# Rescheduling of the GLA output normalisation and rounding, the start-up squares and some constant and load definitions in the two-layer trunk kernel

A Trainium2 kernel in raw Bass, reviewed for correctness before it was run.

## The reference

~~~python
import math
import jax, jax.numpy as jnp
from jax import lax
import numpy as np
D_MODEL = 2048
BATCH = 1
SEQ = 256
DEPTH = 2
CHUNK = 64
Q_BLOCK = 128
MLA_HEADS = 8
Q_LORA = 512
KV_LORA = 256
NOPE_DIM = 128
ROPE_DIM = 64
QK_HEAD = NOPE_DIM + ROPE_DIM
MLA_V_DIM = 128
MLA_WIDTH = MLA_HEADS * MLA_V_DIM
ROPE_BASE = 10000.0
GLA_HEADS = 4
GLA_DK = 128
GLA_DV = 256
GLA_K_WIDTH = GLA_HEADS * GLA_DK
GLA_WIDTH = GLA_HEADS * GLA_DV
GATE_RANK = 16
GATE_TAU = 16.0
MIX_WIDTH = MLA_WIDTH + GLA_WIDTH
IN_SPLITS = (Q_LORA, KV_LORA, ROPE_DIM, GLA_K_WIDTH, GLA_K_WIDTH, GLA_WIDTH, GATE_RANK, GLA_WIDTH)
IN_DIM = sum(IN_SPLITS)
D_FF = 5632
CONV_W = 3
NORM_EPS = 1e-6
kernel_name = "hybrid_mla_gla_convffn_trunk"
def rms_norm(x, gain):
    x32 = x.astype(jnp.float32)
    y = x32 * lax.rsqrt(jnp.mean(x32 * x32, axis=-1, keepdims=True) + NORM_EPS)
    return (y * gain.astype(jnp.float32)).astype(x.dtype)
def split_cols(z, sizes):
    outs, start = [], 0
    for s in sizes:
        outs.append(z[..., start:start + s])
        start += s
    return outs
def apply_rope(x, cos, sin):
    x1, x2 = x[..., :ROPE_DIM // 2], x[..., ROPE_DIM // 2:]
    return jnp.concatenate([x1 * cos - x2 * sin, x2 * cos + x1 * sin], axis=-1)
def block_causal_attention(q, k, v):
    B, H, S, Dq = q.shape
    nb = S // Q_BLOCK
    scale = 1.0 / math.sqrt(Dq)
    qb = q.reshape(B, H, nb, Q_BLOCK, Dq).transpose(2, 0, 1, 3, 4)
    key_chunk = jnp.arange(S) // CHUNK
    def one_block(args):
        q_blk, b = args
        q_chunk = (b * Q_BLOCK + jnp.arange(Q_BLOCK)) // CHUNK
        s = jnp.einsum('bhqd,bhkd->bhqk', q_blk, k).astype(jnp.float32) * scale
        mask = key_chunk[None, :] <= q_chunk[:, None]
        s = jnp.where(mask[None, None], s, jnp.float32(-1e30))
        p = jax.nn.softmax(s, axis=-1)
        return jnp.einsum('bhqk,bhkd->bhqd', p.astype(v.dtype), v)
    out = lax.map(one_block, (qb, jnp.arange(nb)))
    return out.transpose(1, 2, 0, 3, 4).reshape(B, H, S, v.shape[-1])
def mla_mixer(z_cq, z_ckv, z_kr, cos, sin, cq_norm, w_uq, ckv_norm, w_ukv, q_norm, k_norm):
    B, S, _ = z_cq.shape
    q = (rms_norm(z_cq, cq_norm) @ w_uq).reshape(B, S, MLA_HEADS, QK_HEAD)
    kv = (rms_norm(z_ckv, ckv_norm) @ w_ukv).reshape(B, S, MLA_HEADS, NOPE_DIM + MLA_V_DIM)
    k_nope, v = kv[..., :NOPE_DIM], kv[..., NOPE_DIM:]
    k_rope = jnp.broadcast_to(z_kr[:, :, None, :], (B, S, MLA_HEADS, ROPE_DIM))
    k = jnp.concatenate([k_nope, k_rope], axis=-1)
    q = rms_norm(q, q_norm)
    k = rms_norm(k, k_norm)
    q = jnp.concatenate([q[..., :NOPE_DIM], apply_rope(q[..., NOPE_DIM:], cos, sin)], axis=-1)
    k = jnp.concatenate([k[..., :NOPE_DIM], apply_rope(k[..., NOPE_DIM:], cos, sin)], axis=-1)
    out = block_causal_attention(q.transpose(0, 2, 1, 3), k.transpose(0, 2, 1, 3), v.transpose(0, 2, 1, 3))
    return out.transpose(0, 2, 1, 3).reshape(B, S, MLA_WIDTH)
def gla_mixer(z_q, z_k, z_v, z_a, z_g, w_gate, b_gate, out_norm):
    B, S, _ = z_q.shape
    N = S // CHUNK
    def heads(t, d):
        return t.reshape(B, N, CHUNK, GLA_HEADS, d).transpose(0, 3, 1, 2, 4)
    q = heads(z_q, GLA_DK) * (GLA_DK ** -0.5)
    k = heads(z_k, GLA_DK)
    v = heads(z_v, GLA_DV)
    log_a = jax.nn.log_sigmoid((z_a @ w_gate + b_gate).astype(jnp.float32)) / GATE_TAU
    log_a = heads(log_a, GLA_DK)
    bcum = jnp.cumsum(log_a, axis=3)
    bend = bcum[:, :, :, -1:, :]
    k_dec = (k.astype(jnp.float32) * jnp.exp(bend - bcum)).astype(k.dtype)
    u = jnp.einsum('bhncd,bhnce->nbhde', k_dec, v)
    decay = jnp.exp(bend[:, :, :, 0, :]).transpose(2, 0, 1, 3)
    qn = q.transpose(2, 0, 1, 3, 4)
    def step(state, xs):
        u_c, d_c, q_c = xs
        state = state * d_c[..., None] + u_c.astype(jnp.float32)
        o = jnp.einsum('bhcd,bhde->bhce', q_c.astype(jnp.float32), state)
        return state, o
    init = jnp.zeros((B, GLA_HEADS, GLA_DK, GLA_DV), jnp.float32)
    _, o = lax.scan(step, init, (u, decay, qn))
    o = o.transpose(1, 0, 3, 2, 4).reshape(B, S, GLA_HEADS, GLA_DV).astype(z_v.dtype)
    o = rms_norm(o, out_norm).reshape(B, S, GLA_WIDTH)
    return o * jax.nn.silu(z_g)
def causal_dwconv(u, w, b):
    S = u.shape[1]
    up = jnp.pad(u, ((0, 0), (CONV_W - 1, 0), (0, 0)))
    y = b
    for j in range(CONV_W):
        y = y + up[:, j:j + S, :] * w[j]
    return y
def setup_inputs(seed: int = 0) -> dict:
    key = jax.random.key(seed)
    ks = jax.random.split(key, 24)
    L = DEPTH
    def nrm(k, shape, fan_in):
        return jax.random.normal(k, shape, jnp.float32) * (fan_in ** -0.5)
    def gain(k, shape):
        return 1.0 + 0.02 * jax.random.normal(k, shape, jnp.float32)
    x = jax.random.normal(ks[0], (BATCH, SEQ, D_MODEL), jnp.float32)
    positions = jnp.broadcast_to(jnp.arange(SEQ, dtype=jnp.int32), (BATCH, SEQ))
    return {
        "x": x,
        "positions": positions,
        "attn_norm": gain(ks[1], (L, D_MODEL)),
        "w_in": nrm(ks[2], (L, D_MODEL, IN_DIM), D_MODEL),
        "cq_norm": gain(ks[3], (L, Q_LORA)),
        "w_uq": nrm(ks[4], (L, Q_LORA, MLA_HEADS * QK_HEAD), Q_LORA),
        "ckv_norm": gain(ks[5], (L, KV_LORA)),
        "w_ukv": nrm(ks[6], (L, KV_LORA, MLA_HEADS * (NOPE_DIM + MLA_V_DIM)), KV_LORA),
        "q_norm": gain(ks[7], (L, QK_HEAD)),
        "k_norm": gain(ks[8], (L, QK_HEAD)),
        "w_gate": nrm(ks[9], (L, GATE_RANK, GLA_K_WIDTH), GATE_RANK),
        "b_gate": 0.1 * jax.random.normal(ks[10], (L, GLA_K_WIDTH), jnp.float32),
        "gla_out_norm": gain(ks[11], (L, GLA_DV)),
        "mla_out_norm": gain(ks[12], (L, MLA_WIDTH)),
        "w_out": nrm(ks[13], (L, MIX_WIDTH, D_MODEL), MIX_WIDTH),
        "ffn_norm": gain(ks[14], (L, D_MODEL)),
        "w_up": nrm(ks[15], (L, D_MODEL, 2 * D_FF), D_MODEL),
        "conv_w": nrm(ks[16], (L, CONV_W, 2 * D_FF), CONV_W),
        "conv_b": 0.02 * jax.random.normal(ks[17], (L, 2 * D_FF), jnp.float32),
        "w_down": nrm(ks[18], (L, D_FF, D_MODEL), D_FF),
    }
def reference(x, positions, attn_norm, w_in, cq_norm, w_uq, ckv_norm, w_ukv, q_norm, k_norm,
              w_gate, b_gate, gla_out_norm, mla_out_norm, w_out, ffn_norm, w_up, conv_w, conv_b, w_down):
    inv_freq = ROPE_BASE ** (-jnp.arange(0, ROPE_DIM, 2, dtype=jnp.float32) / ROPE_DIM)
    angle = positions.astype(jnp.float32)[..., None] * inv_freq
    cos = jnp.cos(angle)[:, :, None, :].astype(x.dtype)
    sin = jnp.sin(angle)[:, :, None, :].astype(x.dtype)
    for l in range(DEPTH):
        h = rms_norm(x, attn_norm[l])
        z = h @ w_in[l]
        z_cq, z_ckv, z_kr, z_q, z_k, z_v, z_a, z_g = split_cols(z, IN_SPLITS)
        a_out = mla_mixer(z_cq, z_ckv, z_kr, cos, sin, cq_norm[l], w_uq[l], ckv_norm[l], w_ukv[l],
                          q_norm[l], k_norm[l])
        a_out = rms_norm(a_out, mla_out_norm[l])
        g_out = gla_mixer(z_q, z_k, z_v, z_a, z_g, w_gate[l], b_gate[l], gla_out_norm[l])
        x = x + jnp.concatenate([a_out, g_out], axis=-1) @ w_out[l]
        h = rms_norm(x, ffn_norm[l])
        u = causal_dwconv(h @ w_up[l], conv_w[l], conv_b[l])
        gate, up = u[..., :D_FF], u[..., D_FF:]
        x = x + (jax.nn.silu(gate) * up) @ w_down[l]
    return x
_drawn_inputs = setup_inputs
def setup_inputs(seed=0):
    import zlib
    import numpy as np
    out = dict(_drawn_inputs(seed))
    spreads = {}
    factors = {'cq_norm': 4.569,
     'q_norm': 4.064,
     'k_norm': 4.696,
     'gla_out_norm': 5.676,
     'mla_out_norm': 3.046,
     'ffn_norm': 3.231,
     'conv_b': 3.091}
    for name, (base, spread) in spreads.items():
        noise = np.random.default_rng([zlib.crc32(name.encode()), seed]).standard_normal(out[name].shape)
        drawn = base * np.exp(spread * noise) if base else spread * noise
        out[name] = __import__('jax').numpy.asarray(drawn.astype(out[name].dtype))
    for name, factor in factors.items():
        out[name] = (out[name] * factor).astype(out[name].dtype)
    return out
~~~

## The kernel before

This version passed the check below.

Parts that the change does not touch are left out, as marked.

~~~python
from contextlib import ExitStack
import numpy as np
import concourse.bass as bass
from concourse import mybir
F32 = mybir.dt.float32
F32R = mybir.dt.float32r
I32 = mybir.dt.int32
ACT = mybir.ActivationFunctionType
ALU = mybir.AluOpType
AX_X = mybir.AxisListType.X
P = 128
T = 256
TT = T // P
D = 2048
KT = D // P
DEPTH = 2
EPS = 1e-6
NEG = -1e30
Q_LORA, KV_LORA, ROPE, NOPE, VD, HEADS = 512, 256, 64, 128, 128, 8
QK = NOPE + ROPE
GH, GDK, GDV, RANK, TAU, CHUNK = 4, 128, 256, 16, 16.0, 64
GK_W, GV_W = GH * GDK, GH * GDV
C_CQ, C_CKV = 0, Q_LORA
C_KR = C_CKV + KV_LORA
C_GQ = C_KR + ROPE
C_GK = C_GQ + GK_W
C_GV = C_GK + GK_W
C_A = C_GV + GV_W
C_G = C_A + RANK
D_FF = 5632
FT = D_FF // P
GROUP = 4
NG = FT // GROUP
CONV = 3
SLOTS = 3
WORDS = 2048
K_TOK = [0, 6, 10]
K_MISC = 4
K_FEAT = K_TOK[2] + 4
K_UKV = K_FEAT + 18
K_UQ = K_UKV + HEADS // 4
K_OUT = K_UQ + HEADS // 2
K_FFN = K_OUT + 16
GROUP_CHUNKS = 12
CHUNKS = K_FFN + NG * GROUP_CHUNKS
ROUNDS = CHUNKS // SLOTS
U_TOK = 0
U_FEAT = U_TOK + 3
U_UKV = U_FEAT + 9
U_UQ = U_UKV + 6
U_OUT = U_UQ + HEADS
U_FFN = U_OUT + 16
GROUP_UNITS = 12
UNITS = U_FFN + NG * GROUP_UNITS
PAIRS = UNITS // 2
assert DEPTH == 2
assert CHUNKS % SLOTS == 0 and UNITS % 2 == 0 and K_FFN % SLOTS == 0 and U_FFN % 2 == 0
FEAT_COLS = [C_GQ, C_GQ + 256, C_CQ, C_CQ + 256, C_CKV, C_G, C_G + 256, C_G + 512, C_G + 768]
Z_GQ, Z_CQ, Z_CKV, Z_G = 0, 4, 8, 10
H_FEAT, H_UKV, H_UQ, H_FFN = 0, 9, 13, 21
HALF_COPIES = H_FFN + NG * 4
MID_UNITS = 8 + NG * 4
ROW_LOADS = 11 + 3 * DEPTH
TWO_PI = 6.283185307179586
TURN_PARTS = (6.28125, 0.0019350051879882812, 3.01991598196686e-07)
NEARLY_PI = 3.1415925
ROUNDER = 12582912.0
ROPE_BASE = 10000.0
G_ATTN, G_FFN, G_CQ, G_CKV, G_MLA, G_GLA, G_QN, G_QR, G_KN, G_KR = 0, 16, 32, 36, 38, 46, 48, 49, 50, 51
GAINS = 52
FT2 = 2 * FT
PARAMS = GAINS + (CONV + 1) * FT2
CO_ID, CO_ONES, CO_SUF, CO_ROT, CO_IND, CO_FREQ, CO_EPS, CO_EPSQ, CO_ONE_HOT = 0, P, 2 * P, 3 * P, 4 * P, 4 * P + 2, 4 * P + 3, 4 * P + 4, 4 * P + 5
CONSTS = 4 * P + 8
class Signal:
    def __init__(self, sem, n):
        self.sem, self.n = sem, n
    def at(self, turn, count):
        return turn * self.n + count
def trunk_program(nc, t, out):
    with ExitStack() as ctx:
        def sb(name, shape, dt=F32):
            return ctx.enter_context(nc.sbuf_tensor(name, shape, dt))
        def semaphore(name):
            return ctx.enter_context(nc.semaphore(name))
        def signal(name, n):
            return Signal(semaphore(name), n)
        raw = sb("raw", [P, SLOTS, WORDS])
        hi = sb("hi", [P, SLOTS, WORDS], F32R)
        lo = sb("lo", [P, SLOTS, WORDS], F32R)
        xT = sb("xT", [P, KT, T])
        hx = sb("hx", [P, KT, 2 * T], F32R)
        mid = sb("mid", [P, 2 * GROUP, 2 * T], F32R)
        z = sb("z", [P, 18, T])
        zm = sb("zm", [P, T])
        qkn = sb("qkn", [P, 16, T])
        gv = sb("gv", [P, TT, GV_W])
        v = sb("v", [P, TT, HEADS * VD])
        half = sb("half", [P, 2, 2, T])
        sq = sb("sq", [P, 2, 2, T])
        gains = sb("gains", [P, GAINS])
        conv_p = sb("conv_p", [P, CONV + 1, 2, GROUP])
        params_all = sb("params_all", [P, DEPTH, PARAMS])
        cst = sb("cst", [P, CONSTS])
        cos = sb("cos", [P, T])
        sin = sb("sin", [P, T])
# ... lines 107 to 109 left out
        xtok = [z[:, 0:8, :].rearrange("p a b -> p (a b)"), qkn[:, 0:8, :].rearrange("p a b -> p (a b)")]
        rows = gv[:, :, :].rearrange("p a b -> p (a b)")
        gk = qkn[:, 8:12, :].rearrange("p a b -> p (a b)").rearrange("p (t c) -> p t c", t=TT)
        la = qkn[:, 12:16, :].rearrange("p a b -> p (a b)").rearrange("p (t c) -> p t c", t=TT)
        state = v[:, 0, :].rearrange("p (h e) -> p h e", h=GH)
        oT = qkn[:, 0:8, :].rearrange("p (e h) t -> p e (h t)", e=2)
        qn = gv[:, :, :].rearrange("p a b -> p (a b)").rearrange("p (h t) -> p h t", t=T)
# ... lines 117 to 131 left out
        conv_all = params_all[:, :, GAINS:PARAMS].rearrange("p l (j s f) -> p l j s f", j=CONV + 1, s=2)
        ident = cst[:, CO_ID:CO_ID + P]
        ones = cst[:, CO_ONES:CO_ONES + P]
        to_column = [cst[:, CO_ONE_HOT + 1 - i:CO_ONE_HOT + 3 - i] for i in range(2)]
        suf = cst[:, CO_SUF:CO_SUF + P]
        rot = cst[:, CO_ROT:CO_ROT + P]
        ind = cst[:, CO_IND:CO_IND + 2]
        freq = cst[:, CO_FREQ:CO_FREQ + 1]
        eps = cst[:, CO_EPS:CO_EPS + 1]
        eps_q = cst[:, CO_EPSQ:CO_EPSQ + 1]
        decay = small[:, 0:16]
        top = small[:, 16:20]
# ... lines 144 to 149 left out
        G = ctx.enter_context(nc.psum_tensor("G", [P, 4, 512], F32))
        X = ctx.enter_context(nc.psum_tensor("X", [P, 4, 512], F32))
# ... lines 152 to 155 left out
        def normed_at(j):
            order = [4, 5, 6, 0, 7, 1, 2, 3]
            return sum(3 if i >= 4 else 1 for i in order[:order.index(j) + 1])
        def gain(col):
            return gains[:, col:col + 1]
        def x_bank(s):
            return (X, G)[s // 4][:, s % 4, :]
        OUT_BY_ACT = 5
# ... lines 164 to 171 left out
        def head_parts(buf, k):
            rows = buf[:, k % SLOTS, 0:4 * 2 * QK].rearrange("p (a c) -> p a c", a=4)
            as_loaded = rows.rearrange("p a (h c) -> p a h c", h=2)
            for a, b in ((0, NOPE), (NOPE, QK)):
                used = rows[:, :, 2 * a:2 * b].rearrange("p a (h c) -> p a h c", h=2)
                yield used, as_loaded[:, :, :, a:b]
        raw_landed = [semaphore(f"raw_landed{s}") for s in range(SLOTS)]
        hi_ready = semaphore("hi_ready")
        lo_ready = semaphore("lo_ready")
        slot_free = semaphore("slot_free")
        unit_done = semaphore("unit_done")
        unit_free = semaphore("unit_free")
        half_copied = semaphore("half_copied")
        const_landed = semaphore("const_landed")
        rows_landed = semaphore("rows_landed")
        at_column_0 = semaphore("at_column_0")
        x_landed = semaphore("x_landed")
        zeroed = semaphore("zeroed")
        rows_turned = semaphore("rows_turned")
        rows_copied = semaphore("rows_copied")
        x_turned = semaphore("x_turned")
        x_copied = semaphore("x_copied")
        out_turned = semaphore("out_turned")
        out_copied = [semaphore(f"out_copied{i}") for i in range(2)]
        out_stored = semaphore("out_stored")
        params_set = signal("params_set", 1)
        gate_landed = signal("gate_landed", 32)
        misc_landed = [signal(f"misc_landed{i}", 16) for i in range(2)]
        in_squared = signal("in_squared", 8)
        in_square_used = signal("in_square_used", 6)
        ff_squared = signal("ff_squared", 8)
        ff_square_used = signal("ff_square_used", 6)
# ... lines 204 to 233 left out
        o_scale = signal("o_scale", 4)
        o_scaled = signal("o_scaled", 8)
        g_silu = signal("g_silu", 1)
        o_gated = signal("o_gated", 4)
# ... lines 238 to 270 left out
        x_added = semaphore("x_added")
        pads_zeroed = signal("pads_zeroed", 2)
        X_ADDS = U_FFN - U_OUT + NG * 8
# ... lines 274 to 289 left out
        TURN_ROUNDS, TURN_PAIRS = 2 * GROUP_CHUNKS // SLOTS, GROUP_UNITS
# ... lines 291 to 302 left out
        def _(sp):
            def load(r, k, shape, src, at_start=False):
                n = shape[0] * shape[1]
                dst = raw[:, k % SLOTS, 0:n].rearrange("p (a b) -> p a b", a=shape[0])
                sp.wait_ge(lo_ready, r * SLOTS + k + 1)
                if at_start:
                    sp.sem_inc(at_column_0, 1)
                sp.dma_start(dst, src.rearrange("o p k n -> p (o k) n")).then_inc(raw_landed[k % SLOTS], 16)
            sp.dma_start(cst[:, :], t["consts"]).then_inc(const_landed, 16)
            for i in range(TT):
                sp.dma_start(xtok[i], t["x"][0, i * P:(i + 1) * P, :]).then_inc(x_landed, 16)
            def first_chunks(r, k, layer, which=(0, 1)):
                for q in which:
                    load(r, k + q, (4, 512), w_in[layer:layer + 1, :, 4 * q:4 * q + 4, C_GK:C_GK + 512])
            first_chunks(0, 0, 0, (0,))
            def row(l, at, n, src):
                sp.dma_start(rows[at:at + n, l * P:(l + 1) * P], src).then_inc(rows_landed, 16)
            def both_rows(at, n, src):
                sp.dma_start(rows[at:at + n, 0:DEPTH * P].rearrange("a (l b) -> a l b", l=DEPTH),
                             src.rearrange("l (a b) -> a l b", b=P)).then_inc(rows_landed, 16)
            for l in range(DEPTH):
                row(l, G_ATTN, 16, t["attn_norm"][(l + 1) % DEPTH].rearrange("(a b) -> a b", b=P))
            both_rows(G_FFN, 16, t["ffn_norm"])
            both_rows(G_CQ, 4, t["cq_norm"])
            both_rows(G_CKV, 2, t["ckv_norm"])
            both_rows(G_MLA, 8, t["mla_out_norm"])
            both_rows(G_GLA, 2, t["gla_out_norm"])
            for col, name in ((G_QN, "q_norm"), (G_KN, "k_norm")):
                both_rows(col, 1, t[name][:, 0:NOPE])
                for i in range(2):
                    sp.dma_start(rows[col + 1:col + 2, 0:DEPTH * P].rearrange("a (l b) -> a l b", l=DEPTH)[:, :, i * ROPE:(i + 1) * ROPE],
                                 t[name][:, NOPE:QK].rearrange("l (a b) -> a l b", b=ROPE)).then_inc(rows_landed, 16)
            for l in range(DEPTH):
                at = (DEPTH + l * (CONV + 1)) * P
                sp.dma_start(rows[0:FT2, at:at + CONV * P].rearrange("a (j b) -> a j b", j=CONV),
                             t["conv_w"][l].rearrange("j (a b) -> a j b", b=P)).then_inc(rows_landed, 16)
                sp.dma_start(rows[0:FT2, at + CONV * P:at + (CONV + 1) * P],
                             t["conv_b"][l].rearrange("(a b) -> a b", b=P)).then_inc(rows_landed, 16)
            def up(l, g, par, r, k, ur, u):
                for f in range(2):
                    for side in range(2):
                        for h in range(2):
                            load(r, k + 4 * f + 2 * side + h, (8, 256),
                                 w_up[bass.ds(l, 1), :, 8 * h:8 * h + 8,
                                      bass.ds(g * (GROUP * P) + (f * 256 + side * D_FF), 256)])
            def down(l, g, par, r, k, ur, u):
                for q in range(4):
                    load(r, k + q, (4, 512),
                         w_down[bass.ds(l, 1), :, bass.ds(g * GROUP, GROUP), 512 * q:512 * q + 512])
            first_chunks(0, 0, 0, (1,))
            with sp.Fori(0, DEPTH) as l:
                L, r = bass.ds(l, 1), l * ROUNDS
                def tokens_block(j, first=0):
                    for q in range(first, 4):
                        c0 = C_GK + 512 * j
                        load(r, K_TOK[j] + q, (4, 512), w_in[L, :, 4 * q:4 * q + 4, c0:c0 + 512])
                tokens_block(0, 2)
                for h in range(2):
                    k = K_MISC + h
                    dst = raw[:, k % SLOTS, 0:8 * 80].rearrange("p (a b) -> p a b", a=8)
                    sp.wait_ge(lo_ready, r * SLOTS + k + 1)
                    for a, b, c0 in ((0, ROPE, C_KR), (ROPE, ROPE + RANK, C_A)):
                        src = w_in[L, :, 8 * h:8 * h + 8, c0:c0 + b - a].rearrange("o p k n -> p (o k) n")
                        if a == 0:
                            sp.dma_start(dst[:, :, a:b], src).then_inc(raw_landed[k % SLOTS], 16)
                        else:
                            sp.dma_start(dst[:, :, a:b], src).then_inc(misc_landed[h].sem, 16)
                tokens_block(1)
                tokens_block(2)
# ... lines 372 to 378 left out
                for h in (1, 0):
                    for i in range(8):
                        load(r, K_OUT + 8 * (1 - h) + i, (8, 256), w_out[L, :, 8 * h:8 * h + 8, 256 * i:256 * i + 256],
                             i + h == 0)
                mlp_order(sp, l, up, down)
                first_chunks(r, CHUNKS, DEPTH - 1)
            for n in range(8):
                g, i = n // 2, n % 2
                if n < OUT_BY_ACT:
                    sp.wait_ge(out_copied[0], n + 1)
                else:
                    sp.wait_ge(out_copied[1], n + 1 - OUT_BY_ACT)
                sp.dma_start(out[0, i * P:(i + 1) * P, 512 * g:512 * g + 512], out_tok(n)).then_inc(out_stored, 16)
            sp.wait_ge(out_stored, 16 * 8)
        @block.gpsimd
        def _(pool):
            def sum_squares(squared, used, turn):
                for i in range(1, 7):
# ... lines 397 to 399 left out
                    pool.tensor_tensor(sq_sum, sq[:, 0, :, :] if i == 1 else sq_sum, sq[:, i % 2, :, :],
                                       ALU.add).then_inc(used.sem, 1)
            sum_squares(in_squared, in_square_used, 0)
            with pool.Fori(0, DEPTH) as l:
                pool.wait_ge(params_set.sem, params_set.at(l, 1))
                pool.dma_start(wg[64:64 + RANK, :], t["w_gate"][bass.ds(l, 1)].rearrange("o a b -> (o a) b")).then_inc(gate_landed.sem, 16)
                pool.dma_start(wg[64 + RANK:64 + RANK + 1, :], t["b_gate"][bass.ds(l, 1)]).then_inc(gate_landed.sem, 16)
                pool.dma_start(cos[:, :].bitcast(I32), t["positions"].to_broadcast([P, T])).then_inc(positions_landed.sem, 16)
                def o_gate(h):
                    o = oT[:, :, h * T:(h + 1) * T]
                    pool.wait_ge(o_scaled.sem, o_scaled.at(l, 2 * h + 2))
                    pool.tensor_tensor(o, o, z[:, Z_G + 2 * h:Z_G + 2 * h + 2, :], ALU.mult).then_inc(o_gated.sem, 1)
                def o_round_off(h):
# ... lines 413 to 417 left out
                o_gate(0)
                for h in range(1, GH):
                    o_gate(h)
                    o_round_off(h - 1)
                o_round_off(GH - 1)
                for h in range(1, HEADS - 1):
                    pool.wait_ge(a_squared.sem, a_squared.at(l, h + 1))
# ... lines 425 to 428 left out
                sum_squares(ff_squared, ff_square_used, l)
                sum_squares(in_squared, in_square_used, l + 1)
        @block.scalar
        def _(act):
# ... lines 433 to 437 left out
            def split(r, k, l=None):
# ... lines 439 to 444 left out
                if K_UQ <= k < K_OUT:
                    for (_, part), (dst, _) in zip(head_parts(raw, k), head_parts(hi, k)):
                        ins = act.activation(dst, part, ACT.Copy)
                    ins.then_inc(hi_ready, 1)
                else:
                    act.activation(hi[:, k % SLOTS, 0:n], raw[:, k % SLOTS, 0:n], ACT.Copy).then_inc(hi_ready, 1)
            def copy_half(u, banks=2):
                act.activation(half[:, u % 2, 0:banks, :], bank2(u)[:, 0:banks, T:2 * T],
                               ACT.Copy).then_inc(half_copied, 1)
            def square_x(squared, used, turn, i):
                if i >= 2:
                    act.wait_ge(used.sem, used.at(turn, i - 1))
# ... lines 457 to 483 left out
                    if s % 2:
                        act.wait_ge(slot_free, r * SLOTS + (k + s + 1 + SLOTS))
                        act.wait_ge(unit_free, ur * 2 + u + s // 2 + 1)
                        copy_half(u + s // 2)
                if k == K_FFN:
                    mid_round(l, g, par, 1)
            def down(l, g, par, r, k, ur, u):
                for q in range(4):
                    split(r, k + q + 2)
                    if q == 1 and k + 4 < CHUNKS:
                        mid_round(l, g + 1, 1 - par, 1)
                    if k + 4 == CHUNKS:
                        for i in ((), (0, 1), (2, 3), (4, 5, 6, 7))[q]:
                            act.wait_ge(unit_free, ur * 2 + u + i + 3)
                            square_x(in_squared, in_square_used, l + 1, i)
                            round_x(0, i, gains[:, G_ATTN:G_ATTN + KT])
            split(0, 0)
            for i in range(3):
                act.wait_ge(x_copied, i + 1)
                square_x(in_squared, in_square_used, 0, i)
            act.wait_ge(rows_copied, DEPTH)
            for i in range(8):
                act.wait_ge(x_copied, i + 1)
                round_x(0, i, params_all[:, DEPTH - 1, G_ATTN:G_ATTN + KT])
                if i == 1:
                    square_x(in_squared, in_square_used, 0, 3)
                    split(0, 1)
                for j in {1: (4,), 3: (5,), 7: (6, 7)}.get(i, ()):
                    act.wait_ge(x_copied, j + 1)
                    square_x(in_squared, in_square_used, 0, j)
            with act.Fori(0, DEPTH) as l:
                r = l * ROUNDS
                def copy_uq(j):
                    act.wait_ge(unit_done, l * MID_UNITS + 4 + j + 1)
                    copy_half(U_UQ + 2 * j)
                    split(r, K_UQ + j + 2)
                    act.wait_ge(slot_free, r * SLOTS + K_UQ + j + 1 + SLOTS)
                    copy_half(U_UQ + 2 * j + 1, 1)
                def copy_ukv(j):
                    for i in range(2):
                        act.wait_ge(unit_done, l * MID_UNITS + 2 * j + i + 1)
                        copy_half(U_UKV + 3 * j + i)
                        if i == 0:
                            split(r, K_UKV + j + 2)
                def o_square(h):
                    act.activation(sq[:, h % 2, :, :], oT[:, :, h * T:(h + 1) * T], ACT.Square).then_inc(o_squared.sem, 1)
                def o_mean_root(h):
                    act.wait_ge(o_summed.sem, o_summed.at(l, h + 1))
                    act.activation(rs[:, (h % 2) * T:(h % 2 + 1) * T], X[:, h, 0:T], ACT.Sqrt,
                                   bias=eps, scale=1.0 / GDV).then_inc(o_root.sem, 1)
                def o_round(h):
                    act.wait_ge(o_gated.sem, o_gated.at(l, h + 1))
                    act.activation(hx[:, 8 + 2 * h:10 + 2 * h, 0:T], oT[:, :, h * T:(h + 1) * T], ACT.Copy).then_inc(o_high.sem, 1)
                def qk_square(j):
                    u = U_UQ + 2 * j + 2 if j < 4 else U_UKV + (0, 1, 3, 4)[j - 4] + 1
                    act.wait_ge(unit_free, l * UNITS + u + 2)
                    if turn_of(j) >= 1:
# ... lines 541 to 572 left out
                for i in range(9):
# ... lines 574 to 597 left out
                        o_square(1)
                    if i == 7:
                        o_mean_root(0)
                        o_mean_root(1)
                        o_square(2)
                        o_square(3)
                        act.wait_ge(c_ready.sem, c_ready.at(l, 3))
                        for i in range(2):
                            act.activation(qkr[64 * i:64 * i + 64, 4:8, :],
                                           zm[0:64, :].rearrange("p (o t) -> p o t", o=1).to_broadcast([64, 4, T]),
                                           ACT.Copy).then_inc(kr_spread.sem, 1)
                    if i == 8:
                        act.wait_ge(o_scaled.sem, o_scaled.at(l, 4))
                        o_mean_root(2)
                        o_mean_root(3)
                copy_ukv(0)
                act.wait_ge(z_scaled.sem, z_scaled.at(l, 9))
                act.activation(z[:, Z_G:Z_G + 8, :], z[:, Z_G:Z_G + 8, :], ACT.Silu).then_inc(g_silu.sem, 1)
                copy_ukv(1)
                act.wait_ge(kr_spread.sem, kr_spread.at(l, 2))
                qk_square(4)
                o_round(0)
                o_round(1)
                for j in range(4):
                    qk_mean_root(4 + j)
                    qk_square((5 + j) % 8)
                    copy_uq(j)
                    if 1 <= j < 3:
                        o_round(1 + j)
                for j in range(4):
                    qk_mean_root(j)
                    if j < 3:
                        qk_square(j + 1)
                    split(r, K_OUT + j + 2)
                def exps(h):
                    act.wait_ge(tops_scaled.sem, tops_scaled.at(l, h + 1))
                    if h >= 2:
                        act.wait_ge(probs_turned.sem, probs_turned.at(l, h - 1))
                    for b in range(TT):
                        a0, a1 = (0, P) if b == 0 else (P, 3 * P)
                        at = 2 * (h % 2) + b
                        act.activation(prob[:, h % 2, a0:a1], X[:, h % 2, a0:a1], ACT.Exp,
                                       bias=ntop[:, at:at + 1], scale=norms[:, 2 * h + b:2 * h + b + 1],
                                       accum_out=sums[:, at:at + 1]).then_inc(exps_done.sem, 1)
                exps(0)
                split(r, K_OUT + 6)
                for h in range(HEADS):
                    if h + 1 < HEADS:
                        exps(h + 1)
                    act.wait_ge(probs_turned.sem, probs_turned.at(l, h + 1))
                    if h >= 2:
                        act.wait_ge(values_done.sem, values_done.at(l, h - 1))
                    act.activation(probT[:, h % 2, 0:3 * P], X[:, 2, 0:3 * P], ACT.Copy).then_inc(probs_copied.sem, 1)
                    if h in (1, 3, 5):
                        split(r, K_OUT + 7 + h // 2)
                    if h >= 1:
# ... lines 654 to 661 left out
                def x_pair(i):
                    act.wait_ge(unit_free, l * UNITS + U_OUT + 8 + i + 1 + 2)
                    square_x(ff_squared, ff_square_used, l, i)
                for i in range(8):
                    split(r, K_OUT + 8 + i + 2)
# ... lines 667 to 680 left out
        def _(dve):
            def split(r, k):
# ... lines 683 to 685 left out
                if K_UQ <= k < K_OUT:
                    for (_, part), (h, _), (dst, _) in zip(head_parts(raw, k), head_parts(hi, k), head_parts(lo, k)):
                        ins = dve.tensor_tensor(dst, part, h.bitcast(F32), ALU.subtract)
                    ins.then_inc(lo_ready, 1)
                else:
                    dve.tensor_tensor(lo[:, s, 0:n], raw[:, s, 0:n], hi[:, s, 0:n].bitcast(F32),
                                      ALU.subtract).then_inc(lo_ready, 1)
            def add_halves(u, dst, banks=2):
                dve.tensor_tensor(dst, bank2(u)[:, 0:banks, 0:T], half[:, u % 2, 0:banks, :],
                                  ALU.add).then_inc(unit_free, 1)
            def add_to_x(l, u, n, tile):
# ... lines 697 to 795 left out
            def x_out(s):
                dve.wait_ge(x_turned, s + 1)
                dve.tensor_copy(xT[:, 2 * s:2 * s + 2, :], x_bank(s).rearrange("p (a t) -> p a t", a=2)).then_inc(x_copied, 1)
            for s in range(4):
                x_out(s)
            split(0, 0)
            for l in range(DEPTH):
                dve.wait_ge(rows_turned, l + 1)
                dve.tensor_copy(params_all[:, l, :], X[:, l, 0:PARAMS]).then_inc(rows_copied, 1)
            x_out(4)
            x_out(5)
            dve.wait_ge(rows_copied, DEPTH)
            for i in range(8):
                round_off_x(0, 0, i, params_all[:, DEPTH - 1, G_ATTN:G_ATTN + KT])
                if i == 0:
                    x_out(6)
# ... lines 812 to 814 left out
            with dve.Fori(0, DEPTH) as l:
# ... lines 816 to 820 left out
                def tokens_out(j):
# ... lines 822 to 827 left out
                    if j == 0:
                        norm_scale_x(l, 0)
                    dst = gk if j == 0 else gv[:, :, 512 * (j - 1):512 * j]
                    for b in range(TT):
                        ins = dve.tensor_scalar(dst[:, b, :], bank2(U_TOK + j)[:, b, :], x_scale_rows[:, b:b + 1], None, ALU.mult)
                    ins.then_inc(unit_free, 1)
                def state_step(n):
                    dve.wait_ge(update_done.sem, update_done.at(l, n + 1))
                    if n >= 1:
                        dve.wait_ge(reads_done.sem, reads_done.at(l, n))
                        dve.wait_ge(state_ready.sem, state_ready.at(l, 4 * n))
                    for h in range(GH):
                        new = X[:, h // 2, (h % 2) * GDV:(h % 2 + 1) * GDV]
                        if n == 0:
# ... lines 842 to 845 left out
                def copy_reads(n):
                    dve.wait_ge(reads_done.sem, reads_done.at(l, n + 1))
                    o_chunk = oT.rearrange("p e (h t) -> p h e t", h=GH)[:, :, :, n * CHUNK:(n + 1) * CHUNK]
                    dve.tensor_scalar(o_chunk, X[:, 2, :].rearrange("p (h e t) -> p h e t", h=GH, e=2),
                                      GDK ** -0.5, None, ALU.mult).then_inc(reads_copied.sem, 1)
                def o_normed(h):
                    s = rs[:, (h % 2) * T:(h % 2 + 1) * T]
                    dve.wait_ge(o_root.sem, o_root.at(l, h + 1))
                    dve.reciprocal(s, s).then_inc(o_scale.sem, 1)
                    dve.wait_ge(o_scale.sem, o_scale.at(l, h + 1))
                    for e in range(2):
                        o = oT[:, e, h * T:(h + 1) * T]
                        dve.scalar_tensor_tensor(o, o, gain(G_GLA + e), s, ALU.mult, ALU.mult).then_inc(o_scaled.sem, 1)
                tokens_out(0)
                for s in range(2):
# ... lines 861 to 887 left out
                for i in range(9):
# ... lines 889 to 911 left out
                    if i == 7:
                        o_normed(0)
                        o_normed(1)
                dve.wait_ge(c_ready.sem, c_ready.at(l, 3))
                def uq_out(j):
# ... lines 917 to 942 left out
                                      ALU.mult).then_inc(diag_ready.sem, 1)
                def k_normed(j):
                    dve.wait_ge(k_scale_spread.sem, k_scale_spread.at(l, j - 3))
                    two = kn[:, 2 * j - 8:2 * j - 6, :]
                    dve.scalar_tensor_tensor(two, two, gain_qk, X[:, j % 2, :].rearrange("p (a t) -> p a t", a=2),
                                             ALU.mult, ALU.mult).then_inc(qk_normed.sem, 1)
                    for i in range(2):
                        lanes = slice(64 * i, 64 * i + 64)
                        one = qkr[lanes, j, :]
                        dve.scalar_tensor_tensor(one, one, gains[lanes, G_KR:G_KR + 1], X[lanes, j % 2, i * T:(i + 1) * T],
                                                 ALU.mult, ALU.mult).then_inc(qk_normed.sem, 1)
                def rope(j):
                    n = turn_of(j)
                    dve.wait_ge(rope_turned.sem, rope_turned.at(l, n + 1))
                    if n >= 2:
                        dve.wait_ge(rope_done.sem, rope_done.at(l, n - 1))
                    dve.wait_ge(qk_normed.sem, qk_normed.at(l, normed_at(j)))
                    dve.tensor_tensor(rope_tmp[:, j % 2, :], X[:, 2 + j % 2, 0:T], sin[:, :],
                                      ALU.mult).then_inc(rope_parts.sem, 1)
                    dve.tensor_tensor(qkr[:, j, :], qkr[:, j, :], cos[:, :], ALU.mult).then_inc(rope_parts.sem, 1)
                    dve.wait_ge(rope_parts.sem, rope_parts.at(l, 2 * n + 2))
                    dve.tensor_tensor(qkr[:, j, :], qkr[:, j, :], rope_tmp[:, j % 2, :], ALU.add).then_inc(rope_done.sem, 1)
                def out_g(i):
                    dve.wait_ge(slot_free, r * SLOTS + K_OUT + i + 1 + SLOTS)
                    add_to_x(l, U_OUT + i, i, 2 * i)
                dve.wait_ge(table_step.sem, table_step.at(l, 3))
                ukv_out(0)
                ukv_out(1)
                o_normed(2)
                k_diagonals(4)
                uq_out(0)
                o_normed(3)
                dve.wait_ge(o_scaled.sem, o_scaled.at(l, 2 * GH))
                k_diagonals(5)
                k_normed(4)
                uq_out(1)
                k_diagonals(6)
                k_normed(5)
                rope(4)
                uq_out(2)
                k_diagonals(7)
                k_normed(6)
                rope(5)
                uq_out(3)
                inverse(0)
                q_gain(0)
                k_normed(7)
                rope(6)
                split(r, K_OUT + 2)
                out_g(0)
                inverse(1)
                q_gain(1)
                rope(7)
                rope(0)
                split(r, K_OUT + 3)
                out_g(1)
                inverse(2)
                q_gain(2)
                rope(1)
                split(r, K_OUT + 4)
# ... lines 1003 to 1081 left out
        def _(pe):
# ... lines 1083 to 1151 left out
            pe.wait_ge(rows_landed, ROW_LOADS * 16)
            for l in range(DEPTH):
                pe.wait_ge(x_copied, l + 1)
                pe.transpose(X[:, l, 0:GAINS], rows[0:GAINS, l * P:(l + 1) * P], ident[0:GAINS, 0:GAINS])
                for j in range(CONV + 1):
                    at = (DEPTH + l * (CONV + 1) + j) * P
                    mm = pe.transpose(X[:, l, GAINS + j * FT2:GAINS + (j + 1) * FT2], rows[0:FT2, at:at + P],
                                      ident[0:FT2, 0:FT2])
                mm.then_inc(rows_turned, 1)
            pe.wait_ge(rows_copied, DEPTH)
            pe.wait_ge(x_copied, 6)
            with pe.Fori(0, DEPTH) as l:
                r, ur = l * ROUNDS, l * PAIRS
                def tokens_block(j):
# ... lines 1166 to 1180 left out
                def update(n):
                    if n >= 1:
                        pe.wait_ge(state_ready.sem, state_ready.at(l, 4 * n))
                    lanes, i = slice(64 * (n % 2), 64 * (n % 2) + 64), n // 2
                    for h in range(GH):
                        mm = pe.matmul(X[:, h // 2, (h % 2) * GDV:(h % 2 + 1) * GDV], gk[lanes, i, h * GDK:(h + 1) * GDK],
                                       gv[lanes, i, h * GDV:(h + 1) * GDV], start=True, stop=True)
                    mm.then_inc(update_done.sem, 1)
                def reads(n):
                    pe.wait_ge(state_ready.sem, state_ready.at(l, 4 * n + 4))
                    if n >= 1:
                        pe.wait_ge(reads_copied.sem, reads_copied.at(l, n))
                    for h in range(GH):
                        for e in range(2):
                            mm = pe.matmul(X[:, 2, (2 * h + e) * CHUNK:(2 * h + e + 1) * CHUNK],
# ... lines 1196 to 1209 left out
                tokens_block(0)
                norm_sums(l, 0, in_squared, in_square_used, l)
                for h in range(2):
                    w_hi, w_lo = take(r, K_MISC + h)
# ... lines 1214 to 1227 left out
                for i in range(TT):
                    pe.matmul(X[:, 2 + i, :], suf, la[:, i, :], start=True, stop=True)
                for h in range(GH):
                    for i in range(TT):
                        mm = pe.matmul(X[:, 1, 4 * h + 2 * i:4 * h + 2 * i + 2], la[:, i, h * GDK:(h + 1) * GDK], ind,
# ... lines 1233 to 1337 left out
                exchange(6)
                pe.wait_ge(o_ready.sem, o_ready.at(l, GH))
                out_g(0)
                qk_sum(1)
# ... lines 1342 to 1399 left out
            for n in range(8):
                pe.wait_ge(unit_free, UNITS * DEPTH + (2 if n >= 6 else 0))
                if 4 <= n < 6:
                    pe.wait_ge(out_copied[0], n - 3)
# ... lines 1404 to 1407 left out
def shape_constants():
    c = np.zeros((P, CONSTS), np.float32)
    at = np.arange(P)
    c[:, CO_ID:CO_ID + P] = np.eye(P)
    c[:, CO_ONES:CO_ONES + P] = 1
    c[:, CO_ONE_HOT + 1] = 1
    c[:, CO_SUF:CO_SUF + P] = (at[:, None] > at[None, :]) & (at[:, None] // CHUNK == at[None, :] // CHUNK)
    for m in range(P):
        if m % ROPE < ROPE // 2:
            c[m + ROPE // 2, CO_ROT + m] = -1
        else:
            c[m - ROPE // 2, CO_ROT + m] = 1
    for i in range(2):
        c[64 * i:64 * i + 64, CO_IND + i] = 1
# ... lines 1422 to 1425 left out
def kernel(**inputs):
# ... lines 1427 to 1430 left out
    for name, a in [*inputs.items(), ("consts", shape_constants())]:
        a = np.ascontiguousarray(a)
        arrays[f"in_{name}"] = a
        aps[name] = nc.dram_tensor(f"in_{name}", a.shape, mybir.dt.from_np(a.dtype), kind="ExternalInput").ap()
    out = nc.dram_tensor("out_0", (1, T, D), F32, kind="ExternalOutput").ap()
# ... lines 1436 to 1439 left out
~~~

## The change

The change smooths the order of work around the GLA output path. VectorE normalises heads 2 and 3 between and right after the two `ukv_out` steps, so that ScalarE can round heads 2 and 3 one `copy_uq` step earlier. At start-up the squares of x pairs 4 to 7 are spread evenly, one after every second `round_x`, instead of two at the end. The constant column offsets are written relative to one another, and a long DMA destination is given a name.

~~~diff
--- before.py
+++ after.py
@@ -69,10 +69,11 @@
 G_ATTN, G_FFN, G_CQ, G_CKV, G_MLA, G_GLA, G_QN, G_QR, G_KN, G_KR = 0, 16, 32, 36, 38, 46, 48, 49, 50, 51
 GAINS = 52
 FT2 = 2 * FT
 PARAMS = GAINS + (CONV + 1) * FT2
-CO_ID, CO_ONES, CO_SUF, CO_ROT, CO_IND, CO_FREQ, CO_EPS, CO_EPSQ, CO_ONE_HOT = 0, P, 2 * P, 3 * P, 4 * P, 4 * P + 2, 4 * P + 3, 4 * P + 4, 4 * P + 5
-CONSTS = 4 * P + 8
+CO_ID, CO_ONES, CO_SUF, CO_ROT, CO_IND = 0, P, 2 * P, 3 * P, 4 * P
+CO_FREQ, CO_EPS, CO_EPSQ, CO_ONE_HOT = CO_IND + 2, CO_IND + 3, CO_IND + 4, CO_IND + 5
+CONSTS = CO_ONE_HOT + 3
 class Signal:
     def __init__(self, sem, n):
         self.sem, self.n = sem, n
     def at(self, turn, count):
@@ -329,9 +330,10 @@
             both_rows(G_GLA, 2, t["gla_out_norm"])
             for col, name in ((G_QN, "q_norm"), (G_KN, "k_norm")):
                 both_rows(col, 1, t[name][:, 0:NOPE])
                 for i in range(2):
-                    sp.dma_start(rows[col + 1:col + 2, 0:DEPTH * P].rearrange("a (l b) -> a l b", l=DEPTH)[:, :, i * ROPE:(i + 1) * ROPE],
+                    dst = rows[col + 1:col + 2, 0:DEPTH * P].rearrange("a (l b) -> a l b", l=DEPTH)
+                    sp.dma_start(dst[:, :, i * ROPE:(i + 1) * ROPE],
                                  t[name][:, NOPE:QK].rearrange("l (a b) -> a l b", b=ROPE)).then_inc(rows_landed, 16)
             for l in range(DEPTH):
                 at = (DEPTH + l * (CONV + 1)) * P
                 sp.dma_start(rows[0:FT2, at:at + CONV * P].rearrange("a (j b) -> a j b", j=CONV),
@@ -507,11 +509,11 @@
                 round_x(0, i, params_all[:, DEPTH - 1, G_ATTN:G_ATTN + KT])
                 if i == 1:
                     square_x(in_squared, in_square_used, 0, 3)
                     split(0, 1)
-                for j in {1: (4,), 3: (5,), 7: (6, 7)}.get(i, ()):
-                    act.wait_ge(x_copied, j + 1)
-                    square_x(in_squared, in_square_used, 0, j)
+                if i % 2:
+                    act.wait_ge(x_copied, 5 + i // 2)
+                    square_x(in_squared, in_square_used, 0, 4 + i // 2)
             with act.Fori(0, DEPTH) as l:
                 r = l * ROUNDS
                 def copy_uq(j):
                     act.wait_ge(unit_done, l * MID_UNITS + 4 + j + 1)
@@ -621,10 +623,10 @@
                 for j in range(4):
                     qk_mean_root(4 + j)
                     qk_square((5 + j) % 8)
                     copy_uq(j)
-                    if 1 <= j < 3:
-                        o_round(1 + j)
+                    if j < 2:
+                        o_round(2 + j)
                 for j in range(4):
                     qk_mean_root(j)
                     if j < 3:
                         qk_square(j + 1)
@@ -966,14 +968,14 @@
                     dve.wait_ge(slot_free, r * SLOTS + K_OUT + i + 1 + SLOTS)
                     add_to_x(l, U_OUT + i, i, 2 * i)
                 dve.wait_ge(table_step.sem, table_step.at(l, 3))
                 ukv_out(0)
+                o_normed(2)
                 ukv_out(1)
-                o_normed(2)
+                o_normed(3)
+                dve.wait_ge(o_scaled.sem, o_scaled.at(l, 2 * GH))
                 k_diagonals(4)
                 uq_out(0)
-                o_normed(3)
-                dve.wait_ge(o_scaled.sem, o_scaled.at(l, 2 * GH))
                 k_diagonals(5)
                 k_normed(4)
                 uq_out(1)
                 k_diagonals(6)
~~~

## The check

The check is the build for the chip, then a run in the instruction-level simulator with its race detector on. The run must end, and the outputs must be finite and agree with the reference within bounds. The ways it can end:

A. it passes
B. a data race: two accesses to the same memory (SBUF, PSUM or DRAM) that nothing orders, a PSUM bank conflict among them
C. a semaphore race: a wait that different increments can meet, or an increment or clear that is not ordered with a wait and can change what the wait sees
D. deadlock or hang: instructions wait on each other for ever, whether the build finds the cycle, the simulator stops, or the run times out
E. NaN or inf turns up in an output or on the way
F. wrong values: finite, but they differ from the reference by more than the check allows
G. a read of memory that was never written or still holds another tile's data, or an access out of bounds
H. the build refuses the kernel: no space, an operand or instruction that the hardware rules do not allow, or a check of the builder such as low-precision accumulation
I. the chip stops the program with an error

## The review, before the run

**Constants.** `CO_IND = 4 * P` gives FREQ 4P+2, EPS 4P+3, EPSQ 4P+4, ONE_HOT 4P+5 and `CONSTS` 4P+8. These are the old numbers.

**The named `dst` in the SP stream.** The access pattern is the same, and `load` has its own local `dst`. `ROW_LOADS` is untouched because the number of DMAs is the same.

**Start-up squares on ScalarE.**
- With `if i % 2`, i = 1, 3, 5, 7 waits for `x_copied` 5, 6, 7, 8 and squares pairs 4, 5, 6, 7. Pairs 0 to 3 are squared as before, so `in_squared` still reaches 8, in the same order.
- Only pair 6 moves, from after `round_x` 7 to after `round_x` 5.
- Its `x_copied` 7 comes from `x_out(6)`, which VectorE issues after `round_off_x` 0. That needs only `round_x` 0. The next trip waits for 7 anyway, so no new cycle appears.
- Slot `sq[:, 0]` is guarded by `used.at(turn, i - 1)`, here 5. GpSimd's add number 4, the last reader of that slot, is earlier in its stream. Add 5 needs `in_squared` 6, which square 5 at i = 3 provides.

**Deadlock around `o_normed`.**
- `o_normed(2)` and `o_normed(3)` wait for `o_root` 3 and 4. ScalarE issues `o_mean_root(2)` and `o_mean_root(3)` at i == 8, before `copy_ukv(0)`. `ukv_out(0)` consumes the halves from `copy_ukv(0)`, so both roots exist before VectorE reaches the moved calls.
- `o_round(2)` now follows `copy_uq(0)` and needs `o_gated` 3. GpSimd reaches it after `o_round_off(0)`, and it needs `o_scaled` 6, which depends on nothing beyond `ukv_out(0)`.
- `o_round(3)` follows `copy_uq(1)` and needs `o_gated` 4. GpSimd must first pass `o_round_off(1)`, which needs `o_round(1)`, issued before the loop. It also needs `o_scaled` 8, which depends on `ukv_out(1)` and so on `copy_ukv(1)`, earlier on ScalarE.
- Rounds still run 0, 1, 2, 3, so `o_high` and `o_gated` keep their meaning. `if j < 2` with `2 + j` covers heads 2 and 3 once each.

**Buffers written earlier.** `o_round(2)` and `o_round(3)` write `hx[:, 12:16, 0:T]` one UQ pair earlier.
- The old code already wrote `hx[:, 12:14]` with UQ pairs 2 and 3 still to run, and each pair reads all the cq tiles. Those tiles therefore do not hold cq.
- If they held ckv, its last reader is before UQ unit 0 on TensorE, and `copy_uq(0)` waits for that unit's `unit_done`.
- x was last read there by the feature units, long finished.

**VectorE same-engine hazards.** This place deserves the least trust, because the aliases of `rs` and the diagonal buffers are not shown. The Trainium skill's VectorE page says that program order alone does not make a same-engine read-after-write safe, so moving `dve.wait_ge(o_scaled.sem, o_scaled.at(l, 2 * GH))` matters.
- It still follows `o_normed(3)` directly and now precedes both `k_diagonals(4)` and `k_diagonals(5)`. Any reuse of `rs` by a diagonal is guarded at least as well as before.
- What it no longer separates is `uq_out(0)` from `k_diagonals(5)` and `k_normed(4)`. The later pairs `uq_out(1)`, `k_diagonals(6)`, `k_normed(5)` run with no such wait in the version that passed. Their operands (`qn` and `qkr[:, 0]` against `kn`, `qkr[:, 4]` and the diagonals) differ.
- `kn` from `ukv_out` is still ordered before `k_normed` by this wait, since both `ukv_out` calls precede `o_normed(3)`.
- `ukv_out(1)` now follows `o_normed(2)` with no wait. It cannot write `rs` or `oT`: in the old order it ran before `o_normed(2)` while those already held live data.

**Counts and PSUM.** The `unit_free` order is unchanged: ukv 0, ukv 1, uq 0. `o_scale` and `o_scaled` still count heads in order. The moved calls touch no PSUM.

**Numerics.** The same operations run on the same operands.

Chances: A 93%, B 3%, C 0.5%, D 1.5%, E 0.3%, F 1%, G 0.4%, H 0.2%, I 0.1%.

Forecast: A

## The result

The version passed the check.

## Which parts matter

Each of these was run through the same check:

- the change without its part at lines 333 to 333 (from `sp.dma_start(rows[col + 1:col + 2, 0:DEPTH * P].rearrange("a (l b) -> `) of the kernel before: passed the check
- the change without its part at lines 511 to 513 (from `for j in {1: (4,), 3: (5,), 7: (6, 7)}.get(i, ()):`) of the kernel before: passed the check
- the change without its part at lines 970 to 975 (from `ukv_out(1)`) of the kernel before: passed the check

## Why

The changes to the constants and to the named `dst` alter no number. `CO_IND + 2` to `CO_IND + 5` and `CO_ONE_HOT + 3` give the same values as before, 4P+2 to 4P+5 and 4P+8. The run without the part at line 333 passed, as two spellings of one access pattern should.

**Start-up squares.** For i = 1, 3, 5, 7 the new lines wait for `x_copied` 5, 6, 7, 8 and square pairs 4, 5, 6, 7. Against the old dictionary only pair 6 moves, from after `round_x` 7 to after `round_x` 5.
- Its input is ordered by `act.wait_ge(x_copied, 5 + i // 2)`. ScalarE would wait for the same value 7 on the next trip anyway.
- The wait inside `square_x`, `used.at(turn, i - 1)`, asks for 5 here. GpSimd reaches 5 after pair 5, which is squared at i = 3.
- Writing `4 + i // 2` in the wait would have let pair 4 be read under `x_out(4)`, with only `x_copied` 4 known. Not run.
- The run without this part passed, so old and new orders both hold.

**The earlier `o_normed(2)` and `o_normed(3)`.** In ScalarE's code `o_mean_root(2)` and `o_mean_root(3)` stand at i == 8, before `copy_ukv(0)`. In VectorE's code both normalisations stand after `ukv_out(0)`, which consumes what `copy_ukv(0)` makes. `o_root` 3 and 4 are therefore raised before VectorE asks for them. `rs` and `oT` already held live data while the old `ukv_out(1)` ran, so running `o_normed(2)` before it adds no overwrite.

**The earlier `o_round(2)` and `o_round(3)`.** `if j < 2` with `2 + j` names heads 2 and 3 once each, so `o_high` keeps four steps per layer. `o_gated` is raised by GpSimd, whose code did not change.
- Head 2 needs `o_gated` 3, hence `o_scaled` 6, which asks nothing beyond `ukv_out(0)`.
- Head 3 needs `o_gated` 4, hence `o_scaled` 8, and so `ukv_out(1)`. Its source, `copy_ukv(1)`, stands earlier on ScalarE.
- Keeping `1 + j` with `j < 2` would have rounded head 1 twice and head 3 never. Not run.
- The two streams must agree on how early they go. If `o_round(3)` stood before `copy_uq(0)` while `o_normed(3)` still stood after `uq_out(0)`, ScalarE would wait for a value that VectorE could give only after `copy_uq(0)`. Not run.

The run without the part at lines 970 to 975 kept the new rounding with the old VectorE order, and it passed. There `o_normed(3)` follows `uq_out(0)`, whose source `copy_uq(0)` stands before `o_round(3)` on ScalarE. The earlier rounding therefore does not depend on the VectorE move.

**The wait on all eight scalings.** `dve.wait_ge(o_scaled.sem, o_scaled.at(l, 2 * GH))` moved together with `o_normed(3)`. It still stands before `k_diagonals(5)` and now also before `k_diagonals(4)` and `uq_out(0)`. The old order had no such wait before those two, so nothing lost a guard there. What it no longer separates is `k_diagonals(4)` and `uq_out(0)` from `k_diagonals(5)` and the instructions after it. The check found no pair among them that needed it.

**Not settled.** The bodies of `uq_out`, `ukv_out`, `k_diagonals` and `o_round_off` and several aliases are left out, so their own waits are inferred from the order and the passes. The rounding part and the constants part were never left out alone. No run shows whether the new order is faster.

## On a chip

The pass says nothing about speed, which this reordering seeks. The Trainium skill's SBUF page says that a VectorE instruction with two SBUF inputs and a GpSimd instruction that reads SBUF exclude each other for the whole instruction. If `rs`, whose alias is not shown, lies in SBUF, `o_normed` and `o_gate` are such a pair, so their overlap on a chip is open.

## The review in hindsight

The forecast was right. The deciding step was the one under "Deadlock around `o_normed`": "ScalarE issues `o_mean_root(2)` and `o_mean_root(3)` at i == 8, before `copy_ukv(0)`." With that, each moved wait was traced back to an increment that stands earlier in its own stream, and no cycle was left.

The count of squares was also worked out with numbers, and it found that only pair 6 moves.

One step was thinner than its conclusion. For `hx` the review showed that `hx[:, 12:14]` was already written with UQ pairs 2 and 3 still to run, then drew the conclusion for all of `hx[:, 12:16]`. The other half needs its own line: the old `if 1 <= j < 3: o_round(1 + j)` wrote `hx[:, 14:16]` after `copy_uq(2)`, with pair 3 still to run. The conclusion stands.

The review put least trust in the VectorE same-engine hazards, where the `o_scaled` wait moved. Its list of what that wait no longer separates left out `k_diagonals(4)`, which the old wait also kept apart from `k_diagonals(5)` and `k_normed(4)`. The run without the VectorE part passed as well, so both placements are safe under the check.

## What to carry to other kernels

When work moves earlier on one engine, follow each wait it contains back to the increment, and check that the increment's engine can reach it without anything that stands after the waiter. When a wait moves, list the pairs of instructions it no longer separates as well as those it newly guards. The Trainium skill's VectorE page says that program order alone does not make a read after a write on that engine safe. When a loop condition and an index change together, write out which items each trip names and check that each is named once.
